# A change to a kernel

A Trainium2 kernel in raw Bass. Each change is traced through the code before it is run; then its result is given, and at the end why.

## The inputs

From the reference program:

~~~python
D_MODEL = 1024
BATCH = 1
SEQ = 1024
DEPTH = 1
HEAD = 64
RMS_EPS = 1e-6
A_WIDTH = D_MODEL
A_HEADS = A_WIDTH // HEAD
DECAY_LORA = 64
ICL_LORA = 64
GATE_LORA = 128
VRES_LORA = 32
A_COLS = 3 * A_WIDTH + DECAY_LORA + ICL_LORA + GATE_LORA
A_SPLITS = (A_WIDTH, 2 * A_WIDTH, 3 * A_WIDTH, 3 * A_WIDTH + DECAY_LORA, 3 * A_WIDTH + DECAY_LORA + ICL_LORA)
GN_EPS = 64e-5
DILATION_GROUPS = ((128, 1), (512, 4), (2048, 16))
B_HEADS_PER_GROUP = 4
B_HEADS = B_HEADS_PER_GROUP * len(DILATION_GROUPS)
B_WIDTH = B_HEADS * HEAD
B_OUT = B_HEADS_PER_GROUP * HEAD
B_COLS = 3 * B_WIDTH
DIL_BLOCK = 128
ROPE_THETA = 10000.0
C_WIDTH = D_MODEL
C_GROUPS = 8
C_CHUNK = 128
C_COLS = 2 * C_WIDTH
LN_EPS = 1e-5
N_BRANCHES = 3
GATE_COLS = N_BRANCHES * D_MODEL
IN_COLS = A_COLS + B_COLS + C_COLS + GATE_COLS
IN_SPLITS = (A_COLS, A_COLS + B_COLS, A_COLS + B_COLS + C_COLS)
N_GROUPS = 4
EXPERTS_PER_GROUP = 8
N_EXPERTS = N_GROUPS * EXPERTS_PER_GROUP
TOP_K = 2
~~~

The reference program's inputs, by name, type and shape:

~~~text
x: float32 [1, 1024, 1024]
norm_mix: float32 [1, 1024]
w_in: float32 [1, 1024, 10752]
mu_a: float32 [1, 3328]
w_decay0: float32 [1, 1024]
w_decay2: float32 [1, 64, 1024]
a0: float32 [1, 1024]
a2: float32 [1, 64, 1024]
g2: float32 [1, 128, 1024]
k_k: float32 [1, 1024]
k_a: float32 [1, 1024]
r_k: float32 [1, 16, 64]
lnx_w: float32 [1, 1024]
lnx_b: float32 [1, 1024]
vres_mu: float32 [0, 32]
vres_w1: float32 [0, 1024, 32]
vres_w2: float32 [0, 32, 1024]
vres_b: float32 [0, 1024]
sgu_ln_w: float32 [1, 1024]
sgu_ln_b: float32 [1, 1024]
sgu_ws: float32 [1, 8, 128, 128]
sgu_bs: float32 [1, 8, 128]
gate_b: float32 [1, 3, 1024]
w_pa: float32 [1, 1024, 1024]
w_pb: float32 [1, 256, 1024]
w_pc: float32 [1, 1024, 1024]
w_out: float32 [1, 1024, 1024]
norm_ffn: float32 [1, 1024]
router_grp: float32 [1, 1024, 4]
router_grp_b: float32 [1, 4]
router_exp: float32 [1, 1024, 32]
router_exp_b: float32 [1, 32]
moe_w1: float32 [1, 32, 1024, 512]
moe_w3: float32 [1, 32, 1024, 512]
moe_w2: float32 [1, 32, 512, 1024]
norm_final: float32 [1024]
~~~

## The kernel

This version passes the check below. Parts that the changes do not touch are left out, as marked.

~~~python
from contextlib import ExitStack
import concourse.bass as bass
from concourse import mybir
import numpy as np
F32 = mybir.dt.float32
I32 = mybir.dt.int32
U32 = mybir.dt.uint32
ALU = mybir.AluOpType
ACT = mybir.ActivationFunctionType
AX = mybir.AxisListType
ds = bass.ds
P = 128
T = 1024
D = 1024
KT = D // P
NT = T // P
HALF = 512
HEAD = 64
A_WIDTH = D
PAIRS = A_WIDTH // P
# ... lines 21 to 39 left out
B_OUT = B_GROUP_HEADS * HEAD
# ... lines 41 to 47 left out
RMS_EPS = 1e-6
# ... lines 49 to 53 left out
N_EXPERTS = N_GROUPS * PER_GROUP
FF = D // 2
# ... lines 56 to 61 left out
UNITS = WHOLE + (SMALL + 1) // 2
TOP_HALF = 2 * WHOLE + SMALL
MAX_EXTRA = 24
LIST_STEPS = 7
EXTRA_RUN = 4
RING = 10
# ... lines 68 to 72 left out
def unit_order():
# ... lines 74 to 78 left out
    middle = (len(halves) + 1) // 2
# ... lines 80 to 139 left out
class Steps:
    def __init__(self, sem, names, lead):
        self.sem, self.names, self.lead, self.seen = sem, names, lead, 0
    def start(self, engine):
        engine.sem_inc(self.sem, self.lead * len(self.names))
    def mark(self, name):
        assert self.names[self.seen % len(self.names)] == name, (name, self.names[self.seen % len(self.names)])
        self.seen += 1
        return self.sem
    def after(self, name, i=0):
        return (i + self.lead) * len(self.names) + self.names.index(name) + 1
class Kit:
    def __init__(self, nc, tag, ctx, cleared_later=None):
        self.nc, self.tag, self.ctx, self.cleared_later = nc, tag, ctx, cleared_later
    def sb(self, name, shape, dt=F32):
        return self.ctx.enter_context(self.nc.sbuf_tensor(f"{self.tag}_{name}", shape, dt))
    def ps(self, name, shape, dt=F32):
        return self.ctx.enter_context(self.nc.psum_tensor(f"{self.tag}_{name}", shape, dt))
    def sem(self, name):
        if self.cleared_later is not None:
            self.cleared_later.append(self.nc.alloc_semaphore(f"{self.tag}_{name}"))
            return self.cleared_later[-1]
        return self.ctx.enter_context(self.nc.semaphore(f"{self.tag}_{name}"))
    def steps(self, name, names, lead=1):
        return Steps(self.sem(name), names, lead)
def weight_columns(w, col, n):
    return w[:, ds(col, n)].rearrange("(k p) n -> p k n", p=P)
def norm_block(nc, k, x, table_rows, ident_d, hT, table, ident, xt, diag, junk, stat, warm, blank, rows, pp, next_loads, next_clears, next_products):
    x_in = [k.sem(f"x_in{t}") for t in range(NT)]
# ... lines 169 to 175 left out
    mean, rstd, scaled, moved = (k.sem(f"norm_{n}") for n in ("mean", "rstd", "scaled", "hT"))
    turned = k.sem("norm_turned")
    prow = pp[:, 4, 0:N_ROWS]
    def bank2(b):
        return pp[:, b:b + 2, :].rearrange("p a n -> p (a n)")
# ... lines 181 to 260 left out
def phase_rwkv(nc, x, table_rows, w_in, w_decay2, a2, g2, cd, hT, table, ident, ya_d, z_channel, z_token, blocks_g, blocks_t, blocks_n, w0, w0_in):
    marks = []
    with ExitStack() as ctx:
# ... lines 264 to 301 left out
        pp = k.ps("pp", [P, 8, HALF])
# ... lines 303 to 335 left out
        def bank2(b):
            return pp[:, b:b + 2, :].rearrange("p a n -> p (a n)")
# ... lines 338 to 409 left out
        xt = [flat[:, t * D:(t + 1) * D] for t in range(NT - 1)]
# ... lines 411 to 473 left out
        def _(pe):
# ... lines 475 to 593 left out
            def turn(p, j):
                if j == 0:
                    pe.wait_ge(PV["Kh"], p + 1)
                    pe.wait_ge(PV["Bh"], p + 1)
                    pe.wait_ge(PV["vadd"], p + 1)
                    if p:
                        pe.wait_ge(PV["Sf"], NCH * p)
                if j == 1:
                    pe.wait_ge(side_out, first_unit(p))
                if j >= 2:
                    pe.wait_ge(PA["TT"], 8 * p + j - 1)
                for a, x in enumerate((at, Kh, v, Bh)):
                    mm = pe.transpose(pp[:, turn_bank(j), a * P:(a + 1) * P], x[:, j * P:(j + 1) * P], ident[:, :])
                mm.then_inc(PM["turn"], 1)
# ... lines 608 to 923 left out
        def _(dve):
# ... lines 925 to 984 left out
                dve.tensor_tensor(kx[:, :], kx[:, :], pinv[:, :], ALU.mult).then_inc(PV["kt"], 1)
# ... lines 986 to 1025 left out
            def invert(p):
# ... lines 1027 to 1030 left out
                for i in range(1, GRID):
                    left = tb[:, 0:i, 0:i].rearrange("p s q -> p q s")
                    right = gb[:, 0:i, i:i + 1].rearrange("p s o -> p o s").to_broadcast([P, i, i])
# ... lines 1034 to 1084 left out
                dve.tensor_tensor(Tt[:, ms, :], Tt[:, ms, :], units(1), ALU.add).then_inc(PV["T4"], 1)
# ... lines 1086 to 1173 left out
def phase_qkv(nc, w_in, w_pc, w0, w0_in, z_u, z_v, ws, bs, ln_w, ln_b, cd, hT, ident, QK, VS, yC, y_extra, rows):
    with ExitStack() as ctx:
# ... lines 1176 to 1185 left out
        st = [k.sb(f"st{u}", [P, 2, 6]) for u in range(2)]
        ag = [k.sb(f"ag{u}", [P, 2]) for u in range(2)]
        rs = [k.sb(f"rs{u}", [P, 1]) for u in range(2)]
        pp = k.ps("pp", [P, 8, HALF])
# ... lines 1190 to 1196 left out
        proj = k.sem("proj")
# ... lines 1198 to 1210 left out
        V = {n: k.sem(f"dve_{n}") for n in ("sin", "cos", "rot", "stats", "mean", "eps", "rstd", "norm", "w", "b", "bias", "out")}
        block = ctx.enter_context(nc.Block())
        def bank2(b):
            return pp[:, b:b + 2, :].rearrange("p a n -> p (a n)")
# ... lines 1215 to 1423 left out
    for group, first, count, windows, blk in SEGMENTS:
        tiles += [(group, first + i, windows, blk) for i in range(max(count, 1))]
    return tiles
def phase_attend(nc, cd, scratch, z_gate, w_pc, ya_d, QK, VS, ident, table, yA, yB, yC, mT, w_pa, w_pb, wp0, wp0_in, w0_in):
    with ExitStack() as ctx:
# ... lines 1429 to 1446 left out
        pp = k.ps("pp", [P, 8, HALF])
# ... lines 1448 to 1460 left out
        V = {n: k.sem(f"dve_{n}") for n in ("mask", "max", "m", "neg", "rden", "O")}
# ... lines 1462 to 1493 left out
        def _(sp):
# ... lines 1495 to 1503 left out
            for r in range(ROUNDS):
# ... lines 1505 to 1509 left out
                if 2 <= r < 6:
                    part = slice(2 * (r - 2), 2 * (r - 1))
# ... lines 1512 to 1588 left out
        def _(act):
            def queries(r):
                for u, n, group, j, windows, blk in pair(r):
# ... lines 1592 to 1594 left out
                    act.activation(q[u][:, :, :], src.rearrange("p a r l -> p a (r l)"), ACT.Copy).then_inc(A["q"], 1)
            def gate(kt):
                act.wait_ge(gate_in[kt // 4], 16)
                act.activation(mT[:, kt, :], mT[:, kt, :], ACT.Sigmoid, bias=table[:, gate_c + kt:gate_c + kt + 1]).then_inc(gate_ok, 1)
            queries(0)
            for r in range(ROUNDS):
# ... lines 1601 to 1610 left out
                for u, n, group, j, windows, blk in pair(r):
                    act.wait_ge(PT, n + 1)
                    act.activation(by_bank(sm[u][:, :, 0:windows * P]), scores_of(u, windows), ACT.Copy).then_inc(A["PT"], 1)
# ... lines 1614 to 1619 left out
            act.activation(yB[:, :, :].rearrange("p c t -> p (c t)"), pp[:, 0:4, :].rearrange("p b n -> p (b n)"),
                           ACT.Copy).then_inc(CA, 1)
        @block.vector
        def _(dve):
# ... lines 1624 to 1630 left out
            for r in range(ROUNDS):
# ... lines 1632 to 1656 left out
                for u, n, group, j, windows, blk in pair(r):
                    dve.wait_ge(A["e"], H * n + H)
                    dve.reciprocal(mx[u][:, 2, :], ob[u][:, B_OUT + H:B_OUT + 2 * H]).then_inc(V["rden"], 1)
# ... lines 1660 to 1666 left out
            def link(ins):
                step[0] += 1
                ins.then_inc(CV, 1)
# ... lines 1670 to 1697 left out
def phase_merge(nc, z_gates, w_pa, w_pb, yA, yB, table, mT, w_out, wo, wo_in, wp0, wp0_in, spare):
    with ExitStack() as ctx:
        k = Kit(nc, "merge", ctx)
        Q = KT // 2
        HK = KT // 2
        zg = [k.sb(f"zg{u}", [P, 2, T]) for u in range(2)]
        wp = [wp0] + [k.sb(f"wp{u}", [P, KT + 2, P]) for u in range(1, 4)]
        T1, T2, T3, T4 = (spare[:, i // 2, (i % 2) * HK * HALF:(i % 2 + 1) * HK * HALF].rearrange("p (k n) -> p k n", k=HK) for i in range(4))
        Ss = [[spare[:, 2, (4 * u + i) * HALF:(4 * u + i + 1) * HALF].rearrange("p (k n) -> p k n", k=HK) for i in range(4)] for u in range(2)]
        m1, e1, e3 = ([spare[:, 3, (2 * i + u) * HALF:(2 * i + u + 1) * HALF] for u in range(2)] for i in range(3))
        pr = [spare[:, 3, (6 + b) * HALF:(7 + b) * HALF] for b in range(2)]
        pp = k.ps("pp", [P, 8, HALF])
# ... lines 1710 to 1713 left out
        m1_s = k.sem("m1_copied")
        V = k.sem("dve")
        block = ctx.enter_context(nc.Block())
        gate_b = ROWS["gate_b"][0]
        marks = {}
        def product(q, name):
            return len(MERGE_ORDER) * q + MERGE_ORDER.index(name) + 1
        def bank(q, name):
            return pp[:, (product(q, name) - 1) % 8, :]
        def corner(kt, lower):
            return wp[kt % 4][:, HK * lower:HK * lower + HK, :]
        def columns(h):
            return slice(h * HALF, (h + 1) * HALF)
        B11, B12, B21, B22 = (yA[:, HK * lower:HK * lower + HK, columns(h)] for lower in range(2) for h in range(2))
        @block.vector
        def _(dve):
            count = [0]
            def op(ins, name):
                count[0] += 1
                marks[name] = count[0]
                ins.then_inc(V, 1)
            def after(name):
                dve.wait_ge(V, marks[name])
            def weight_sums(q):
                a, b = 2 * q, 2 * q + 1
                s1, s2, s3, s4 = Ss[q % 2]
                dve.wait_ge(w_s[a % 4], 32 * (a // 4) + 32)
                dve.wait_ge(w_s[b % 4], 32 * (b // 4) + 32)
                if q >= 2:
                    dve.wait_ge(mm_done, product(q - 2, "M7"))
# ... lines 1744 to 1756 left out
            def gated_bank(bank, kt, h, b, name):
                dve.wait_ge(gates, 2 * kt + b + 1)
                if ("pr", b) in marks:
                    dve.wait_ge(V, marks["pr", b])
# ... lines 1761 to 1763 left out
                if (kt, h) in marks:
                    dve.wait_ge(V, marks[kt, h])
# ... lines 1766 to 1768 left out
            op(dve.tensor_tensor(T1, B12, B11, ALU.subtract), "T1")
            weight_sums(0)
            after("T1")
            op(dve.tensor_tensor(T2, B22, T1, ALU.subtract), "T2")
            op(dve.tensor_tensor(T3, B22, B12, ALU.subtract), "T3")
            after("T2")
            op(dve.tensor_tensor(T4, B21, T2, ALU.subtract), "T4")
            for q in range(Q):
                u, a, b = q % 2, 2 * q, 2 * q + 1
                dve.wait_ge(m1_s, q + 1)
                dve.wait_ge(mm_done, product(q, "M2"))
                if q >= 2:
                    after(f"addC21{q - 2}")
                op(dve.tensor_tensor(e3[u], m1[u], bank(q, "M2"), ALU.add), f"C11{q}")
                after(f"C11{q}")
                gated(e3[u], a, 0, 0, f"C11{q}")
                dve.wait_ge(mm_done, product(q, "M6"))
                if q >= 2:
                    after(f"addC12{q - 2}")
                op(dve.tensor_tensor(e1[u], m1[u], bank(q, "M6"), ALU.add), f"E1{q}")
                if q + 1 < Q:
                    weight_sums(q + 1)
                dve.wait_ge(mm_done, product(q, "M7"))
                after(f"E1{q}")
                after(f"addC11{q}")
                op(dve.tensor_tensor(e3[u], e1[u], bank(q, "M7"), ALU.add), f"E2{q}")
                after(f"E2{q}")
                op(dve.tensor_tensor(e1[u], e1[u], bank(q, "M5"), ALU.add), f"F{q}")
                op(dve.tensor_tensor(m1[u], e3[u], bank(q, "M5"), ALU.add), f"C22{q}")
                after(f"F{q}")
                op(dve.tensor_tensor(e1[u], e1[u], bank(q, "M3"), ALU.add), f"C12{q}")
# ... lines 1800 to 1803 left out
                for n in range(2):
                    dve.wait_ge(mm_done, product(q, f"PB{n}"))
                    gated_bank(bank(q, f"PB{n}"), a, n, 1, f"PB{n}{q}")
                dve.wait_ge(mm_done, product(q, "M4"))
                op(dve.tensor_tensor(e3[u], e3[u], bank(q, "M4"), ALU.add), f"C21{q}")
                after(f"C21{q}")
                gated(e3[u], b, 0, 0, f"C21{q}")
                for n in range(2, 4):
                    dve.wait_ge(mm_done, product(q, f"PB{n}"))
                    gated_bank(bank(q, f"PB{n}"), b, n - 2, 1, f"PB{n}{q}")
        @block.sync
        def _(sp):
            def weights(q):
                for kt in (2 * q, 2 * q + 1):
                    u = kt % 4
                    if q >= 2:
                        sp.wait_ge(mm_done, product(q - 2, "PB3"))
# ... lines 1821 to 1823 left out
            def gates_in(q):
                for u in range(2):
                    if q:
                        sp.wait_ge(V, marks[f"multPB{2 * u + 1}{q - 1}"])
# ... lines 1828 to 1832 left out
            sp.dma_start(wo, w_out.rearrange("(k p) n -> p k n", p=P)).then_inc(wo_in, 16)
# ... lines 1834 to 1837 left out
            sp.wait_ge(wo_in, 16)
        @block.tensor
        def _(pe):
            def claim(q, name):
                n = product(q, name) - 1 - 8
                if n >= 0:
                    pe.wait_ge(V, marks[LAST_READ[MERGE_ORDER[n % len(MERGE_ORDER)]] + str(n // len(MERGE_ORDER))])
                return bank(q, name)
            def multiply(q, name, left, right):
                out = claim(q, name)
                for c in range(HK):
                    mm = pe.matmul(out, left[:, c, :], right[:, c, :], start=c == 0, stop=c == HK - 1)
                mm.then_inc(mm_done, 1)
# ... lines 1851 to 1856 left out
            for q in range(Q):
                a, b = 2 * q, 2 * q + 1
                s1, s2, s3, s4 = Ss[q % 2]
                pe.wait_ge(w_s[a % 4], 32 * (a // 4) + 32)
                multiply(q, "M1", corner(a, 0), B11)
                pe.wait_ge(V, marks[f"S1{q}"])
                pe.wait_ge(V, marks["T1"])
                multiply(q, "M5", s1, T1)
                multiply(q, "M2", corner(a, 1), B21)
                pe.wait_ge(V, marks[f"S2{q}"])
                pe.wait_ge(V, marks["T2"])
                multiply(q, "M6", s2, T2)
                pe.wait_ge(V, marks[f"S4{q}"])
                multiply(q, "M3", s4, B22)
                pe.wait_ge(V, marks["T3"])
                multiply(q, "M7", s3, T3)
                branch_b(q, 0)
                branch_b(q, 1)
                pe.wait_ge(V, marks["T4"])
                pe.wait_ge(w_s[b % 4], 32 * (b // 4) + 32)
                multiply(q, "M4", corner(b, 1), T4)
# ... lines 1878 to 1880 left out
        def _(act):
# ... lines 1882 to 1885 left out
                    act.activation(zg[kt % 2][:, b, :], zg[kt % 2][:, b, :], ACT.Sigmoid, bias=table[:, col:col + 1]).then_inc(gates, 1)
            for q in range(Q):
                act.wait_ge(mm_done, product(q, "M1"))
                if q >= 2:
                    act.wait_ge(V, marks[f"addC22{q - 2}"])
# ... lines 1891 to 1898 stand in the diff
        wr = k.sb("wr", [P, KT, 40])
        rb = k.sb("rb", [P, 40])
        xt = [free[:, u, :] for u in range(2)]
        h2 = [free[:, 2 + u, :] for u in range(2)]
        hb = [free[:, 4 + u, :].rearrange("p (k n) -> p k n", k=KT) for u in range(2)]
        hot = free[:, 4:6, :].rearrange("p a n -> p (a n)").rearrange("p (j t n) -> p j t n", j=2, t=NT)
        junk = free[:, 6, :]
        ramp = free[:, 8, 0:2 * NT * (NB + 1)].rearrange("p (j t b) -> p j t b", j=2, t=NT)
        st = [k.sb(f"st{u}", [P, 4]) for u in range(2)]
        cst = {name: moe["lists"][name] if name in moe["lists"] else k.sb(name, [P, n]) for name, n in ROUTE_TABLES.items()}
        LG = k.sb("LG", [P, NT, 40])
# ... lines 1910 to 1927 left out
        over = moe["over"]
# ... lines 1929 to 1936 left out
        pp = k.ps("pp", [P, 8, HALF])
        x_in = [k.sem(f"x_in{u}") for u in range(2)]
# ... lines 1939 to 1942 left out
        proj = k.sem("proj")
        turned = k.sem("turned")
        logits = k.sem("logits")
        counted = k.sem("counted")
        ranked = k.sem("ranked")
        placed = k.sem("placed")
# ... lines 1949 to 1955 stand in the diff
        pos = pp[:, 7, 0:NT * N_EXPERTS].rearrange("p (t e) -> p t e", t=NT)
        tot = pp[:, 0, 0:N_EXPERTS]
# ... lines 1958 to 1970 stand in the diff
                marks[name] = step[0]
                ins.then_inc(C, 1)
                dve.wait_ge(C, step[0])
            def choose(t):
                if t == 0:
                    dve.wait_ge(in_s, 16 * (5 + tables))
                link(dve.max(g8[:, t, :], LG[:, t, 0:8]))
                link(dve.max_index(gi[:, t, :], g8[:, t, :], LG[:, t, 0:8]))
# ... lines 1979 to 1981 left out
                link(dve.tensor_tensor(em[:, t, :].rearrange("p (g e) -> p g e", g=4),
                                       LG[:, t, 8:40].rearrange("p (g e) -> p g e", g=4),
                                       wide(goh[:, t, :].unsqueeze(2), [P, 4, 8]), ALU.add))
                link(dve.max(e8[:, t, :], em[:, t, :]))
                link(dve.max_index(ei[:, t, :], e8[:, t, :], em[:, t, :]))
                link(dve.tensor_copy(ef[:, t, :], ei[:, t, 0:2]))
# ... lines 1988 to 2008 stand in the diff
                if t == 0:
                    dve.wait_ge(in_s, 16 * (5 + tables))
# ... lines 2011 to 2024 stand in the diff
            link(dve.tensor_scalar(key_col[0:E, :], tot_col[:, 0:1], float(E), cst["rank_col"][0:E, :], ALU.mult, ALU.add))
            link(dve.tensor_scalar(above[0:E, :], key[0:E, :], key_col[0:E, :], None, ALU.is_lt), "above")
            dve.wait_ge(ranked, 1)
            link(dve.tensor_copy(rank[:, :], rank_pp))
# ... lines 2029 to 2035 left out
            link(dve.tensor_tensor(exc[:, :], tot, cap[:, :], ALU.subtract))
            link(dve.tensor_tensor(cnt[:, :, :], wide(exc[:, :].unsqueeze(2), [P, E, 8]),
                                   wide(cst["thresholds"][:, :].unsqueeze(1), [P, E, 8]), ALU.is_gt))
# ... lines 2039 to 2041 left out
            link(dve.tensor_tensor(over[:, 2, :], over[:, 1, :], over[:, 0, :], ALU.subtract))
            link(dve.tensor_scalar(over[:, 3, :], over[:, 2, :], float(SLOTS), float(UNITS * SLOTS), ALU.mult, ALU.add))
            link(dve.tensor_tensor(over[:, 3, :], over[:, 3, :], cap[:, :], ALU.subtract))
# ... lines 2045 to 2075 left out
            link(dve.tensor_copy(unit_i[:, :], uf[:, :]))
# ... lines 2077 to 2080 left out
            link(dve.reciprocal(wts[:, 0, :], sums[:, :, 2]))
            link(dve.tensor_tensor(wts[:, 1, :], wts[:, 0, :], ex[:, :, 4], ALU.mult))
        @block.sync
        def _(sp):
            sp.dma_start(xt[0], x[0:P, :]).then_inc(x_in[0], 16)
            sp.dma_start(xt[1], x[P:2 * P, :]).then_inc(x_in[1], 16)
# ... lines 2087 to 2089 left out
            sp.dma_start(nf[:, :], norm_ffn.rearrange("k p -> (k p)").rearrange("(p k) -> p k", p=P)).then_inc(in_s, 16)
            sp.dma_start(rb[:, 0:4], rb_g.partition_broadcast(P)).then_inc(in_s, 16)
            sp.dma_start(rb[:, 8:40], rb_e.partition_broadcast(P)).then_inc(in_s, 16)
            for name in ROUTE_TABLES:
                sp.dma_start(cst[name][:, :], cd[name]).then_inc(in_s, 16)
# ... lines 2095 to 2103 stand in the diff
                    sp.wait_ge(A.sem, A.after("squares", t))
                    sp.dma_start(xt[u], x[(t + 2) * P:(t + 3) * P, :]).then_inc(x_in[u], 16)
            for u in range(2):
                sp.wait_ge(x2_out[u], 16 * NT // 2)
                sp.wait_ge(h2_out[u], 16 * NT // 2)
        @block.gpsimd
        def _(pool):
            pool.memset(wr[:, :, :], 0.0).then_inc(cleared, 1)
            pool.memset(rb[:, :], NEG).then_inc(cleared, 1)
            for u in range(2):
                pool.wait_ge(h2_out[u], 16 * NT // 2)
            pool.wait_ge(C, marks["tokens"])
            for n in range(2):
                pool.indirect_dma_start(moe["xg"][n][:, :], None, h2_d,
                                        bass.IndirectOffsetOnAxis(ap=tok_u[:, n:n + 1], axis=0)).then_inc(moe["x_s"][n], 16)
        @block.tensor
        def _(pe):
# ... lines 2121 to 2132 stand in the diff
            def logit(t):
# ... lines 2134 to 2140 stand in the diff
            def earlier(dst, ts):
                for i in ts:
                    pe.matmul(dst, cst["ones"][:, :], O[:, 2, i, :], start=i == 0, stop=False)
# ... lines 2144 to 2161 stand in the diff
            earlier(tot, range(NT - 1))
            for i in range(NT - 1):
                pe.matmul(tot_col, O[:, 2, i, :], cst["ones"][:, 0:N_EXPERTS], start=i == 0, stop=False)
            place(NT - 1)
            pe.matmul(tot_col, O[:, 2, NT - 1, :], cst["ones"][:, 0:N_EXPERTS], start=False, stop=True)
            pe.matmul(tot, cst["ones"][:, :], O[:, 2, NT - 1, :], start=False, stop=True).then_inc(counted, 1)
            pe.wait_ge(C, marks["above"])
# ... lines 2169 to 2173 left out
            for j in range(2):
                for t in range(NT):
                    pe.wait_ge(C, marks[f"hot{j}{t}"])
                    mm = pe.matmul(table_pp, hot[:, j, t, :], ramp[:, j, t, :], start=j + t == 0, stop=j == 1 and t == NT - 1)
            mm.then_inc(placed, 1)
            spin(TABLE_SPINS)
        @block.scalar
        def _(act):
# ... lines 2182 to 2195 stand in the diff
            act.activation(ex[:, :, :].rearrange("p t g -> p (t g)"), ex[:, :, :].rearrange("p t g -> p (t g)"),
                           ACT.Exp).then_inc(exps, 1)
def expert_loads():
    loads, last = [], {}
# ... lines 2200 to 2207 left out
def phase_experts(nc, moe, w_d, h2_d, y_d, x2_d, x2, nf, ident, tok_u, unit_i, extra_i, slot_u, wts, norm_final, out, spare):
    with ExitStack() as ctx:
# ... lines 2210 to 2217 left out
        st = k.sb("st", [P, NT, 4])
        pp = k.ps("pp", [P, 8, HALF])
# ... lines 2220 to 2230 left out
        place = {load: i for i, load in enumerate(loads)}
# ... lines 2232 to 2234 left out
        V = k.steps("more_dve", ["xT", "hid"], 2)
        Q = k.steps("more_pool", ["ix"], 2)
        nf_in, spread, summed, added, squares, mean, roots, rstd, scaled, stored = (
            k.sem(f"last_{n}") for n in ("nf_in", "spread", "summed", "added", "squares", "mean", "roots", "rstd", "scaled", "stored"))
# ... lines 2239 to 2245 left out
        def bank2(b):
            return pp[:, b:b + 2, :].rearrange("p a n -> p (a n)")
# ... lines 2248 to 2271 left out
        def _(sp):
# ... lines 2273 to 2282 left out
            sp.dma_start(x2[:, :, :], x2_d.rearrange("(t p) n -> p t n", p=P)).then_inc(x2_in, 16)
# ... lines 2284 to 2295 left out
            for t in range(NT):
                sp.wait_ge(scaled, t + 1)
                sp.dma_start(out[t * P:(t + 1) * P, :], x2[:, t, :]).then_inc(stored, 16)
            sp.wait_ge(stored, 16 * NT)
        @block.gpsimd
        def _(pool):
            for n in range(2, N):
                pool.wait_ge(turned, n - 1)
                pool.indirect_dma_start(xg[n % 2][:, :], None, h2_d,
                                        bass.IndirectOffsetOnAxis(ap=tok_u[:, BLOCK_OF[n]:BLOCK_OF[n] + 1], axis=0)).then_inc(x_s[n % 2], 16)
            Q.start(pool)
            pool.wait_ge(turned, N)
            def body(i):
                pool.wait_ge(M.sem, M.after("turn", i - 1))
                pool.tensor_copy(ix[:, :], tok_u[:, ds(i + UNITS, 1)]).then_inc(Q.mark("ix"), 1)
# ... lines 2311 to 2319 left out
            for t in range(NT):
                for j in range(2):
                    pool.indirect_dma_start(gathered[t][j], None, y_d,
                                            bass.IndirectOffsetOnAxis(ap=slot_u[:, j, t:t + 1], axis=0)).then_inc(y_in[t], 16)
        @block.tensor
        def _(pe):
            def turn(n):
                pe.wait_ge(x_s[n % 2], 16 * (n // 2) + 16)
                if n:
                    pe.wait_ge(xT_s, n)
                for kt in range(KT):
                    mm = pe.transpose(bank2(0)[:, kt * P:(kt + 1) * P], xg[n % 2][:, kt * P:(kt + 1) * P], ident[:, :])
                mm.then_inc(turned, 1)
# ... lines 2333 to 2349 left out
            def lower(n):
                landed(pe, "w2", n)
                pe.wait_ge(hidT_s, n + 1)
                if n:
                    pe.wait_ge(copied, n)
                many = len(RANKS[n])
                rows = P // many
                for c in range(2):
                    for j in range(FF // P):
                        for h in range(many):
                            at = slice(h * rows, h * rows + rows)
                            mm = pe.matmul(pp[at, 6 + c, :], hidT[:, j, at], weights("w2", n, h)[0][:, j, c * HALF:(c + 1) * HALF],
                                           start=j == 0, stop=j == FF // P - 1)
                mm.then_inc(down, 1)
# ... lines 2364 to 2385 left out
            def body(i):
# ... lines 2387 to 2389 left out
                mm.then_inc(M.mark("turn"), 1)
                pe.wait_ge(more_w, 32 * i + 32)
                pe.wait_ge(V.sem, V.after("xT", i))
                for name, w, bank in (("w1", more1, 2), ("w3", more3, 3)):
# ... lines 2394 to 2397 left out
                    mm.then_inc(M.mark(name), 1)
# ... lines 2399 to 2404 left out
                mm.then_inc(M.mark("w2"), 1)
# ... lines 2406 to 2420 left out
        def _(act):
            for n in range(N + 1):
# ... lines 2423 to 2427 left out
                if n:
# ... lines 2429 to 2432 left out
                    act.activation(yo[u][:, :], bank2(6), ACT.Copy).then_inc(copied, 1)
# ... lines 2434 to 2437 left out
            def body(i):
# ... lines 2439 to 2442 left out
                act.activation(act_h[:, :], pp[:, 2, :], ACT.Silu).then_inc(A.mark("silu"), 1)
                act.wait_ge(M.sem, M.after("w2", i))
                act.wait_ge(more_y, 16 * i + 16)
                act.activation(yo[0][:, :], bank2(6), ACT.Copy).then_inc(A.mark("y"), 1)
# ... lines 2447 to 2449 left out
            for t in range(NT):
                if t in PE_TILES:
                    act.wait_ge(summed, PE_TILES.index(t) + 1)
# ... lines 2453 to 2457 left out
                act.activation(junk, total, ACT.Square, accum_out=st[:, t, 0:1]).then_inc(squares, 1)
                act.wait_ge(mean, t + 1)
                act.activation(st[:, t, 2:3], st[:, t, 1:2], ACT.Sqrt).then_inc(roots, 1)
        @block.vector
        def _(dve):
            nf_all = nf[:, :].unsqueeze(2).to_broadcast([P, KT, P])
            def scale(n):
# ... lines 2465 to 2467 left out
                dve.tensor_tensor(xT[n % 2][:, :, :], bank2(0).rearrange("p (k n) -> p k n", k=KT), nf_all, ALU.mult).then_inc(xT_s, 1)
            def overflow_list():
                step = [0]
                def link(ins):
                    step[0] += 1
                    ins.then_inc(listed, 1)
# ... lines 2474 to 2482 left out
                link(dve.tensor_copy(moe["extra_i"][:, :], xf[:, :]))
            scale(0)
            overflow_list()
            for i, t in enumerate(PE_TILES):
                for j in range(2):
                    dve.tensor_scalar(diag[i][j], ident[:, :], wts[:, j, t:t + 1], None, ALU.mult).then_inc(spread, 1)
# ... lines 2489 to 2503 left out
            def body(i):
                dve.wait_ge(M.sem, M.after("turn", i))
                dve.tensor_tensor(xT[0][:, :, :], bank2(0).rearrange("p (k n) -> p k n", k=KT), nf_all, ALU.mult).then_inc(V.mark("xT"), 1)
                dve.wait_ge(M.sem, M.after("w3", i))
                dve.wait_ge(A.sem, A.after("silu", i))
                dve.tensor_tensor(hid[:, :], pp[:, 3, :], act_h[:, :], ALU.mult).then_inc(V.mark("hid"), 1)
            each(dve, body)
            def add(t):
                n = 2 * (t - sum(i < t for i in PE_TILES))
                dve.wait_ge(y_in[t], 32)
                for j in range(2):
                    dve.scalar_tensor_tensor(out=x2[:, t, :], in0=gathered[t][j], scalar=wts[:, j, t:t + 1], in1=x2[:, t, :],
                                             op0=ALU.mult, op1=ALU.add).then_inc(added, 1)
                    dve.wait_ge(added, n + j + 1)
            def normalise(t):
                dve.wait_ge(squares, t + 1)
                dve.tensor_scalar(st[:, t, 1:2], st[:, t, 0:1], 1.0 / D, RMS_EPS, ALU.mult, ALU.add).then_inc(mean, 1)
                dve.wait_ge(roots, t + 1)
                dve.reciprocal(st[:, t, 3:4], st[:, t, 2:3]).then_inc(rstd, 1)
                dve.wait_ge(rstd, t + 1)
                total = bank2(summed_bank(t)) if t in PE_TILES else x2[:, t, :]
                dve.scalar_tensor_tensor(out=x2[:, t, :], in0=total, scalar=st[:, t, 3:4], in1=gain, op0=ALU.mult, op1=ALU.mult).then_inc(scaled, 1)
# ... lines 2526 to 2536 left out
def program(nc, d, c, out):
    with ExitStack() as ctx:
        k = Kit(nc, "main", ctx)
        ident = k.sb("ident", [P, P])
        table = k.sb("table", [P, N_ROWS])
        slot_u = k.sb("slot_u", [P, 2, NT], U32)
        wts = k.sb("wts", [P, 2, NT])
        extra_i = k.sb("extra_i", [P, MAX_EXTRA + 1], I32)
        tok_u = k.sb("tok_u", [P, UNITS + MAX_EXTRA], U32)
        unit_i = k.sb("unit_i", [P, 1], I32)
        nf = k.sb("nf", [P, KT])
        with ExitStack() as mixers:
# ... lines 2549 to 2553 left out
            yAB = k.sb("yAB", [P, PAIRS + B_OUT // P, T])
            with ExitStack() as attention:
# ... lines 2556 to 2559 left out
                phase_qkv(nc, d["w_in"], d["w_pc"], wp0[:, 0:KT, :], w0_in, d["z_channel"][3 * D:, :], d["z_token"], d["sgu_ws"], d["sgu_bs"], d["sgu_ln_w"], d["sgu_ln_b"],
                          c, hT, ident, QK, VS, yC, d["y"][UNITS * SLOTS:, :], yAB)
                mT, yA, yB = hT, yAB[:, 0:PAIRS, :], yAB[:, PAIRS:, :]
                phase_attend(nc, c, d["attn"], d["z_channel"][2 * D:3 * D, :], d["w_pc"], d["ya"], QK, VS, ident, table, yA, yB, yC, mT, d["w_pa"], d["w_pb"], wp0, wp0_in, w0_in)
            with ExitStack() as weights:
                kw = Kit(nc, "moe", weights)
                own_ring = kw.sb("ring", [P, RING - 4, KT * FF])
                ring = [own_ring[:, s, :] for s in range(RING - 4)]
                ring += [mT[:, 4 * s:4 * s + 4, :].rearrange("p k n -> p (k n)") for s in range(2)]
                ring += [yAB[:, 4 * s:4 * s + 4, :].rearrange("p k n -> p (k n)") for s in range(2)]
                wo = own_ring[:, 4:6, :].rearrange("p s (k n) -> p (s k) n", n=D)
                wo_in = kw.sem("wo_in")
                phase_merge(nc, d["z_channel"], d["w_pa"], d["w_pb"], yA, yB, table, mT, d["w_out"], wo, wo_in, wp0, wp0_in, own_ring[:, 0:4, :])
                w_d = {"w1": d["moe_w1"], "w3": d["moe_w3"], "w2": d["moe_w2"]}
                moe = {"ring": ring, "extra_i": extra_i, "w_s": [kw.sem(f"w_s{s}") for s in range(RING)],
                       "x_s": [kw.sem(f"x_s{u}") for u in range(2)], "xg": [kw.sb(f"xg{u}", [P, D]) for u in range(2)]}
                moe["over"], moe["xf"] = kw.sb("over", [P, 5, N_EXPERTS]), kw.sb("xf", [P, MAX_EXTRA + 1])
                moe["lists"] = {name: kw.sb(name, [P, ROUTE_TABLES[name]]) for name in ("extra_ids", "expert_ids")}
                def fetch(engine, i):
                    w, rank = expert_loads()[0][i]
                    dst = ring[i].rearrange("p (k n) -> p k n", k=KT if w != "w2" else FF // P)
# ... lines 2581 to 2587 stand in the diff
    import concourse.bacc as bacc
    from concourse.bass_utils import run_bass_kernel_spmd as run
    nc = bacc.Bacc("TRN2", target_bir_lowering=False, num_devices=1)
    arrays, d, c = {}, {}, {}
    def give(name, a):
# ... lines 2593 to 2597 left out
    d["x"] = give("x", inputs["x"].reshape(T, D))
# ... lines 2599 to 2606 left out
    for name, shape in (("attn", (3, T, OUT_W)), ("x2", (T, D)), ("h2", (T, D)),
# ... lines 2608 to 2614 left out
~~~

## The check

Each version is built for the chip and then run in the instruction-level simulator with its race detector on. The run must end, and the outputs must be finite and agree with the reference within bounds. A version can fail by a data race, a semaphore race, a deadlock, NaN or inf, wrong values, a read of memory that it has not written, or a refusal by the build. The simulator fills memory that was never written with NaN and refuses most reads of bytes that still belong to an earlier tile.

## Change 1, to the kernel above

~~~diff
--- before.py
+++ after.py
@@ -1891,8 +1891,11 @@
                 act.activation(m1[q % 2], bank(q, "M1"), ACT.Copy).then_inc(m1_s, 1)
                 sigmoids(2 * q)
                 sigmoids(2 * q + 1)
+OUT_ORDER = ["M1", "M2", "M5", "M6", "M3", "M7", "M4"]
+OUT_LAST_READ = {"M1": "M1", "M2": "C11", "M5": "F", "M6": "E1", "M3": "C12", "M7": "E2", "M4": "C21"}
+OUT_PAIRS = 3
 def phase_out(nc, x, wr_g, wr_e, rb_g, rb_e, norm_ffn, cd, mT, wo, wo_in, free, ident, x2_d, h2_d, nf,
-              slot_u, wts, unit_i, extra_i, tok_u, moe):
+              slot_u, wts, unit_i, extra_i, tok_u, moe, sums_room):
     with ExitStack() as ctx:
         k = Kit(nc, "out", ctx)
         NB = UNITS + MAX_EXTRA
@@ -1949,7 +1952,10 @@
         exps = k.sem("exps")
         C = k.sem("routed")
         A = k.steps("act", ["squares", "root"], 2)
-        V = k.steps("dve", ["x2", "mean", "rstd", "h2", "hb", "logits"], 2)
+        V = {n: k.sem(f"dve_{n}") for n in ("x2", "mean", "rstd", "h2", "hb", "logits")}
+        blocks = k.sem("blocks")
+        parts = k.sem("parts")
+        m1_s = k.sem("m1_copied")
         block = ctx.enter_context(nc.Block())
         marks = {}
         tables = len(ROUTE_TABLES)
@@ -1958,13 +1964,23 @@
         tot_col = pp[0:N_EXPERTS, 2, 0:N_EXPERTS]
         rank_pp = pp[:, 3, 0:N_EXPERTS]
         table_pp = pp[:, 1, 0:NB + 1]
+        HK = KT // 2
+        T1, T2, T3, T4 = (sums_room[:, i // 2, (i % 2) * HK * HALF:(i % 2 + 1) * HK * HALF].rearrange("p (k n) -> p k n", k=HK) for i in range(4))
+        s1, s2, s3, s4 = (free[:, 7 + 2 * (i // 2), (i % 2) * HALF:(i % 2 + 1) * HALF].rearrange("p (k n) -> p k n", k=HK) for i in range(4))
+        m1, e1, f1 = (k.sb(n, [P, HALF]) for n in ("m1", "e1", "f1"))
+        B11, B12, B21, B22 = (wo[:, HK * lower:HK * lower + HK, h * HALF:(h + 1) * HALF] for lower in range(2) for h in range(2))
         def bank2(b):
             return pp[:, b:b + 2, :].rearrange("p a n -> p (a n)")
+        def product(q, name):
+            return len(OUT_ORDER) * q + OUT_ORDER.index(name) + 1
+        def block_bank(q, name):
+            return pp[:, (product(q, name) - 1) % 4, :]
+        def corner(t, lower):
+            return mT[:, HK * lower:HK * lower + HK, t * P:(t + 1) * P]
         def wide(ap, shape):
             return ap.to_broadcast(shape)
         @block.vector
         def _(dve):
-            V.start(dve)
             step = [0]
             def link(ins, name=None):
                 step[0] += 1
@@ -1988,21 +2004,77 @@
                 for j in range(2):
                     link(dve.tensor_scalar(O[:, j, t, :], cst["expert_ids"][:, :], ef[:, t, j:j + 1], None, ALU.is_equal))
                 link(dve.tensor_tensor(O[:, 2, t, :], O[:, 0, t, :], O[:, 1, t, :], ALU.add), f"chosen{t}")
+            count = [0]
+            def op(ins, name):
+                count[0] += 1
+                marks[name] = count[0]
+                ins.then_inc(parts, 1)
+            def after(name):
+                dve.wait_ge(parts, marks[name])
+            def columns(h):
+                return slice(h * HALF, (h + 1) * HALF)
+            def token_sums(q, names):
+                a, b = 2 * q, 2 * q + 1
+                for name in names:
+                    if q:
+                        dve.wait_ge(blocks, product(q - 1, {"S1": "M5", "S2": "M6", "S3": "M7", "S4": "M3"}[name]))
+                    if name == "S1":
+                        op(dve.tensor_tensor(s1, corner(b, 0), corner(b, 1), ALU.add), f"S1{q}")
+                    elif name == "S2":
+                        after(f"S1{q}")
+                        op(dve.tensor_tensor(s2, s1, corner(a, 0), ALU.subtract), f"S2{q}")
+                    elif name == "S3":
+                        op(dve.tensor_tensor(s3, corner(a, 0), corner(b, 0), ALU.subtract), f"S3{q}")
+                    else:
+                        after(f"S2{q}")
+                        op(dve.tensor_tensor(s4, corner(a, 1), s2, ALU.subtract), f"S4{q}")
+            def add(x, part, name):
+                op(dve.tensor_tensor(x, x, part, ALU.add), name)
+                after(name)
+            def upper(q):
+                xa = xt[0]
+                dve.wait_ge(x_in[0], 16 * q + 16)
+                dve.wait_ge(m1_s, q + 1)
+                add(xa[:, columns(0)], m1[:, :], f"X11{q}")
+                dve.wait_ge(blocks, product(q, "M2"))
+                add(xa[:, columns(0)], block_bank(q, "M2"), f"C11{q}")
+            def middle(q):
+                xa = xt[0]
+                dve.wait_ge(blocks, product(q, "M6"))
+                op(dve.tensor_tensor(e1[:, :], m1[:, :], block_bank(q, "M6"), ALU.add), f"E1{q}")
+                after(f"E1{q}")
+                op(dve.tensor_tensor(f1[:, :], e1[:, :], block_bank(q, "M5"), ALU.add), f"F{q}")
+                after(f"F{q}")
+                add(xa[:, columns(1)], f1[:, :], f"X12{q}")
+                dve.wait_ge(blocks, product(q, "M3"))
+                dve.tensor_tensor(xa[:, columns(1)], xa[:, columns(1)], block_bank(q, "M3"), ALU.add).then_inc(V["x2"], 1)
+            def lower(q):
+                xb = xt[1]
+                dve.wait_ge(x_in[1], 16 * q + 16)
+                add(xb[:, columns(1)], f1[:, :], f"X22{q}")
+                add(xb[:, columns(0)], e1[:, :], f"X21{q}")
+                dve.wait_ge(blocks, product(q, "M7"))
+                add(xb[:, columns(1)], block_bank(q, "M7"), f"C22{q}")
+                add(xb[:, columns(0)], block_bank(q, "M7"), f"E2{q}")
+                dve.wait_ge(blocks, product(q, "M4"))
+                dve.tensor_tensor(xb[:, columns(0)], xb[:, columns(0)], block_bank(q, "M4"), ALU.add).then_inc(V["x2"], 1)
             def residual(t):
                 u = t % 2
                 dve.wait_ge(x_in[u], 16 * (t // 2) + 16)
-                dve.wait_ge(proj, t + 1)
-                dve.tensor_tensor(xt[u], bank2(2 * u), xt[u], ALU.add).then_inc(V.mark("x2"), 1)
+                dve.wait_ge(proj, t - 2 * OUT_PAIRS + 1)
+                dve.tensor_tensor(xt[u], bank2(2 - 2 * u), xt[u], ALU.add).then_inc(V["x2"], 1)
+            def norm(t):
+                u = t % 2
                 dve.wait_ge(A.sem, A.after("squares", t))
-                dve.tensor_scalar(st[u][:, 1:2], st[u][:, 0:1], 1.0 / D, RMS_EPS, ALU.mult, ALU.add).then_inc(V.mark("mean"), 1)
+                dve.tensor_scalar(st[u][:, 1:2], st[u][:, 0:1], 1.0 / D, RMS_EPS, ALU.mult, ALU.add).then_inc(V["mean"], 1)
                 dve.wait_ge(A.sem, A.after("root", t))
-                dve.reciprocal(st[u][:, 3:4], st[u][:, 2:3]).then_inc(V.mark("rstd"), 1)
-                dve.wait_ge(V.sem, V.after("rstd", t))
+                dve.reciprocal(st[u][:, 3:4], st[u][:, 2:3]).then_inc(V["rstd"], 1)
+                dve.wait_ge(V["rstd"], t + 1)
                 if t >= 2:
                     dve.wait_ge(h2_out[u], 16 * (t // 2))
                     dve.wait_ge(turned, t - 1)
                 dve.tensor_scalar(h2[u].rearrange("t (k p) -> t k p", k=KT), xt[u].rearrange("t (p k) -> t k p", k=KT),
-                                  st[u][:, 3:4], None, ALU.mult).then_inc(V.mark("h2"), 1)
+                                  st[u][:, 3:4], None, ALU.mult).then_inc(V["h2"], 1)
             def logit(t):
                 u = t % 2
                 dve.wait_ge(turned, t + 1)
@@ -2011,14 +2083,45 @@
                 if t >= 2:
                     dve.wait_ge(logits, t - 1)
                 dve.tensor_tensor(hb[u], bank2(4).rearrange("p (k n) -> p k n", k=KT),
-                                  nf[:, :].unsqueeze(2).to_broadcast([P, KT, P]), ALU.mult).then_inc(V.mark("hb"), 1)
+                                  nf[:, :].unsqueeze(2).to_broadcast([P, KT, P]), ALU.mult).then_inc(V["hb"], 1)
                 dve.wait_ge(logits, t + 1)
-                dve.tensor_tensor(LG[:, t, :], pp[:, 6, 64 * u:64 * u + 40], rb[:, :], ALU.add).then_inc(V.mark("logits"), 1)
-                dve.wait_ge(V.sem, V.after("logits", t))
-            for t in range(NT):
-                residual(t)
+                dve.tensor_tensor(LG[:, t, :], pp[:, 6, 64 * u:64 * u + 40], rb[:, :], ALU.add).then_inc(V["logits"], 1)
+                dve.wait_ge(V["logits"], t + 1)
+            def follow(t):
                 logit(t)
                 choose(t)
+            dve.wait_ge(wo_in, 16)
+            token_sums(0, ("S1",))
+            op(dve.tensor_tensor(T1, B12, B11, ALU.subtract), "T1")
+            token_sums(0, ("S2",))
+            after("T1")
+            op(dve.tensor_tensor(T2, B22, T1, ALU.subtract), "T2")
+            token_sums(0, ("S4", "S3"))
+            op(dve.tensor_tensor(T3, B22, B12, ALU.subtract), "T3")
+            after("T2")
+            op(dve.tensor_tensor(T4, B21, T2, ALU.subtract), "T4")
+            for q in range(OUT_PAIRS):
+                a, b = 2 * q, 2 * q + 1
+                upper(q)
+                if q:
+                    follow(a - 2)
+                    follow(b - 2)
+                middle(q)
+                norm(a)
+                lower(q)
+                if q + 1 < OUT_PAIRS:
+                    token_sums(q + 1, ("S1",))
+                norm(b)
+                if q + 1 < OUT_PAIRS:
+                    token_sums(q + 1, ("S2", "S4", "S3"))
+            follow(NT - 4)
+            residual(NT - 2)
+            norm(NT - 2)
+            follow(NT - 3)
+            follow(NT - 2)
+            residual(NT - 1)
+            norm(NT - 1)
+            follow(NT - 1)
             E = N_EXPERTS
             dve.wait_ge(counted, 1)
             link(dve.scalar_tensor_tensor(out=key[:, :], in0=tot, scalar=float(E), in1=cst["rank_key"][:, :], op0=ALU.mult, op1=ALU.add))
@@ -2095,9 +2198,9 @@
             for t in range(NT):
                 u = t % 2
                 rows = slice(t * P, t * P + P)
-                sp.wait_ge(V.sem, V.after("x2", t))
+                sp.wait_ge(V["x2"], t + 1)
                 sp.dma_start(x2_d[rows, :], xt[u]).then_inc(x2_out[u], 16)
-                sp.wait_ge(V.sem, V.after("h2", t))
+                sp.wait_ge(V["h2"], t + 1)
                 sp.dma_start(h2_d[rows, :], h2[u]).then_inc(h2_out[u], 16)
                 if t + 2 < NT:
                     sp.wait_ge(x2_out[u], 16 * (t // 2) + 16)
@@ -2121,12 +2224,26 @@
             pe.wait_ge(wo_in, 16)
             def project(t, h, kts):
                 for kt in kts:
-                    mm = pe.matmul(pp[:, 2 * (t % 2) + h, :], mT[:, kt, t * P:(t + 1) * P],
+                    mm = pe.matmul(pp[:, 2 - 2 * (t % 2) + h, :], mT[:, kt, t * P:(t + 1) * P],
                                    wo[:, kt, h * HALF:(h + 1) * HALF], start=kt == 0, stop=kt == KT - 1)
                 return mm
+            def multiply(q, name, left, right):
+                n = product(q, name) - 1 - 4
+                if n >= 0:
+                    read = OUT_LAST_READ[OUT_ORDER[n % len(OUT_ORDER)]]
+                    if read == "M1":
+                        pe.wait_ge(m1_s, n // len(OUT_ORDER) + 1)
+                    elif read in ("C12", "C21"):
+                        pe.wait_ge(V["x2"], 2 * (n // len(OUT_ORDER)) + (1 if read == "C12" else 2))
+                    else:
+                        pe.wait_ge(parts, marks[f"{read}{n // len(OUT_ORDER)}"])
+                for c in range(HK):
+                    mm = pe.matmul(block_bank(q, name), left[:, c, :], right[:, c, :], start=c == 0, stop=c == HK - 1)
+                mm.then_inc(blocks, 1)
             def turn(t):
-                pe.wait_ge(V.sem, V.after("h2", t))
-                pe.wait_ge(V.sem, V.after("hb", t - 1))
+                pe.wait_ge(V["h2"], t + 1)
+                if t:
+                    pe.wait_ge(V["hb"], t)
                 for kt in range(KT):
                     mm = pe.transpose(bank2(4)[:, kt * P:(kt + 1) * P], h2[t % 2][:, kt * P:(kt + 1) * P], ident[:, :])
                 mm.then_inc(turned, 1)
@@ -2134,7 +2251,7 @@
                 u = t % 2
                 if t == 0:
                     pe.wait_ge(in_s, 16 * (5 + tables))
-                pe.wait_ge(V.sem, V.after("hb", t))
+                pe.wait_ge(V["hb"], t + 1)
                 for kt in range(KT):
                     mm = pe.matmul(pp[:, 6, 64 * u:64 * u + 40], hb[u][:, kt, :], wr[:, kt, :], start=kt == 0, stop=kt == KT - 1)
                 mm.then_inc(logits, 1)
@@ -2144,18 +2261,52 @@
             def place(t):
                 pe.wait_ge(C, marks[f"chosen{t}"])
                 return pe.matmul(pos[:, t, :], cst["before"][:, :], O[:, 2, t, :], start=t == 0, stop=True)
-            for t in range(NT):
-                pe.wait_ge(V.sem, V.after("x2", t - 2))
+            def chosen(t):
+                earlier(pos[:, t, :], range(t))
+                place(t)
+            for q in range(OUT_PAIRS):
+                a, b = 2 * q, 2 * q + 1
+                multiply(q, "M1", corner(a, 0), B11)
+                if q:
+                    logit(a - 2)
+                multiply(q, "M2", corner(a, 1), B21)
+                if q:
+                    turn(b - 2)
+                pe.wait_ge(parts, marks[f"S1{q}"])
+                pe.wait_ge(parts, marks["T1"])
+                multiply(q, "M5", s1, T1)
+                if q:
+                    logit(b - 2)
+                    chosen(a - 2)
+                pe.wait_ge(parts, marks[f"S2{q}"])
+                pe.wait_ge(parts, marks["T2"])
+                multiply(q, "M6", s2, T2)
+                if q:
+                    chosen(b - 2)
+                pe.wait_ge(parts, marks[f"S4{q}"])
+                multiply(q, "M3", s4, B22)
+                pe.wait_ge(parts, marks[f"S3{q}"])
+                pe.wait_ge(parts, marks["T3"])
+                multiply(q, "M7", s3, T3)
+                pe.wait_ge(parts, marks["T4"])
+                multiply(q, "M4", corner(b, 1), T4)
+                turn(a)
+            for t in range(2 * OUT_PAIRS, NT):
+                if t % 2:
+                    pe.wait_ge(parts, marks[f"E1{OUT_PAIRS - 1}"])
+                    pe.wait_ge(V["x2"], 2 * OUT_PAIRS)
+                else:
+                    pe.wait_ge(parts, marks[f"E2{OUT_PAIRS - 1}"])
+                    pe.wait_ge(V["x2"], 2 * OUT_PAIRS - 1)
                 project(t, 0, range(KT))
-                if t >= 1:
-                    turn(t - 1)
+                logit(t - 2)
+                turn(t - 1)
                 project(t, 1, range(3))
-                if t >= 1:
+                chosen(t - 2)
+                if t == NT - 1:
                     logit(t - 1)
                 project(t, 1, range(3, KT)).then_inc(proj, 1)
-                if t >= 1:
-                    earlier(pos[:, t - 1, :], range(t - 1))
-                    place(t - 1)
+            chosen(NT - 2)
             turn(NT - 1)
             earlier(pos[:, NT - 1, :], range(NT - 1))
             logit(NT - 1)
@@ -2182,14 +2333,23 @@
             A.start(act)
             for t in range(NT):
                 u = t % 2
-                act.wait_ge(V.sem, V.after("x2", t))
+                if t % 2 == 0 and t // 2 < OUT_PAIRS:
+                    act.wait_ge(blocks, product(t // 2, "M1"))
+                    if t:
+                        act.wait_ge(parts, marks[f"E1{t // 2 - 1}"])
+                    act.activation(m1[:, :], block_bank(t // 2, "M1"), ACT.Copy).then_inc(m1_s, 1)
+                act.wait_ge(V["x2"], t + 1)
                 act.wait_ge(A.sem, A.after("squares", t - 1))
                 act.activation(junk, xt[u], ACT.Square, accum_out=st[u][:, 0:1]).then_inc(A.mark("squares"), 1)
-                act.wait_ge(V.sem, V.after("mean", t))
+                act.wait_ge(V["mean"], t + 1)
                 act.activation(st[u][:, 2:3], st[u][:, 1:2], ACT.Sqrt).then_inc(A.mark("root"), 1)
-                if t < 4:
+                if t < 2:
                     moe["fetch"](act, t)
-            act.wait_ge(proj, NT)
+                if t == 2 * OUT_PAIRS - 1:
+                    act.wait_ge(blocks, product(OUT_PAIRS - 1, "M4"))
+                    for i in range(2, 4):
+                        moe["fetch"](act, i)
+            act.wait_ge(proj, NT - 2 * OUT_PAIRS)
             for i in range(4, STATIC_LOADS):
                 moe["fetch"](act, i)
             act.wait_ge(C, marks["exponents"])
@@ -2581,7 +2741,7 @@
                     engine.dma_start(dst, w_d[w][rank].rearrange("(p k) n -> p k n", p=P)).then_inc(moe["w_s"][i], 16)
                 moe["fetch"] = fetch
                 phase_out(nc, d["x"], d["router_grp"], d["router_exp"], d["router_grp_b"], d["router_exp_b"], d["norm_ffn"], c,
-                          mT, wo, wo_in, yAB, ident, d["x2"], d["h2"], nf, slot_u, wts, unit_i, extra_i, tok_u, moe)
+                          mT, wo, wo_in, yAB, ident, d["x2"], d["h2"], nf, slot_u, wts, unit_i, extra_i, tok_u, moe, own_ring[:, 2:4, :])
                 phase_experts(nc, moe, w_d, d["h2"], d["y"], d["x2"], mT, nf, ident, tok_u, unit_i, extra_i, slot_u, wts, d["norm_final"], out,
                               yAB[:, PAIRS:, :])
 def kernel(**inputs):
~~~

### Trace

1. Hunks in order.
- New constants `OUT_ORDER` (7 products), `OUT_LAST_READ` and `OUT_PAIRS = 3`. `phase_out` gains `sums_room`.
- `V` turns from one `Steps` object into six semaphores. `blocks`, `parts` and `m1_s` are added.
- New views: T1..T4 in `sums_room`, s1..s4 in `free` rows 7 and 9. New tiles `m1`, `e1`, `f1`, and products in banks 0 to 3.
- The vector stream gets the sums, `upper`, `middle`, `lower`, `residual` for tiles 6 and 7, `norm`, `follow`, and a new order.
- The sync waits are renamed to counts.
- The tensor stream gets `multiply`, swapped `project` banks, and a new interleaving of `logit`, `turn` and `chosen`.
- The scalar stream copies M1 to `m1`. Ring loads 2 and 3 move later, and the `proj` wait becomes 2.
- The caller passes `own_ring[:, 2:4, :]`.

2. Is the algebra right? With A11, A12 = `corner(a, 0)`, `corner(a, 1)` and A21, A22 = `corner(b, 0)`, `corner(b, 1)`: s1 = A21+A22, s2 = s1-A11, s3 = A11-A21, s4 = A12-s2. T1 = B12-B11, T2 = B22-T1, T3 = B22-B12, T4 = B21-T2. Tile a receives M1+M2 on the left and M1+M6+M5+M3 on the right. Tile b receives M1+M6+M7+M4 on the left and M1+M6+M5+M7 on the right. Since T4 has its sign reversed, adding M4 is correct. All four blocks agree with the seven-product scheme.

3. Do the new views fit? Each T takes 4*512 = 2048 elements, two to a ring row of 4096, so rows 2 and 3 are filled. Each s takes 512 elements, two to a row of 1024. `yAB` has 8+2 = 10 rows, so row 9 exists. Printed users of `free` are rows 0-6 and 8. Lines 1910 to 1927 are left out and might name others. Loads 0 and 1 go to ring rows 0 and 1. Loads 2 and 3 wait for `product(2, "M4")` = 21, after every matmul that reads a T. Loads from 4 on wait for `proj` 2, which tiles 6 and 7 supply.

4. Space: `m1`, `e1` and `f1` add 3*2 KiB per partition. The phase total cannot be formed from the printed lines, but the merge phase held 16 KiB of `zg` and 15 KiB of `wp`, neither of which is live here. No refusal is visible.

5. Are product banks reused safely? Product n takes bank (n-1)%4 and waits for the last reader of product n-4.
- q=0: M3 (5) waits for `m1_s` 1, M7 (6) for C110, M4 (7) for F0.
- q=1: M1 (8) waits for E10, M2 (9) for `V["x2"]` 1, M5 (10) for E20, M6 (11) for `V["x2"]` 2.
- q=2: products 15 to 21 use banks 2, 3, 0, 1, 2, 3, 0. `project(6)` uses banks 2 and 3 and waits for E22 and x2 5, covering M7 and M3. `project(7)` uses banks 0 and 1 and waits for E12 and x2 6, covering M6 and M4.

The reads are closed. Each four-matmul group starts with `start=c == 0` and is alone in its bank.

6. First pair, run by hand. The tensor stream issues M1 and M2 and, with S1, T1, S2, T2 and S4 marked, M5, M6 and M3, then M7 and M4. It ends with `turn(0)`, which waits for `V["h2"]` 1. Vector `upper(0)` takes `m1_s` 1 and `blocks` 2. `middle(0)` takes 4 and 5 and gives x2 = 1. `norm(0)` gets squares and root from scalar and gives h2 = 1. `lower(0)` takes 6 and 7, both issued ahead of `turn(0)`. `token_sums(1, ("S1",))`, `norm(1)` and the remaining sums follow. Nothing blocks here: `blocks` ends at 7, h2 at 2 and hb at 0.

7. Second pair. What does each stream need at its start?
Tensor order: `multiply(q, "M1", corner(a, 0), B11)`, then `if q: logit(a - 2)`, then `multiply(q, "M2", corner(a, 1), B21)`.
M1 of q=1 has E10 behind it, so it runs and `blocks` becomes 8. `logit(0)` in this stream begins, apart from `in_s`, with `pe.wait_ge(V["hb"], t + 1)`, so it needs hb = 1.
Who increments hb? Only `.then_inc(V["hb"], 1)` in the vector stream's `logit(t)`, reached through `follow(t)`.
Vector order at q=1: `upper(q)`, then `if q: follow(a - 2)`.
Inside `upper(1)`: `x_in[0]` at 32 and `m1_s` at 2 are met, the latter by scalar at t=2 with blocks 8 and E10. Next comes `dve.wait_ge(blocks, product(q, "M2"))`, with product(1, "M2") = 7+1+1 = 9.
`blocks` is 8. The ninth increment is on M2, which stands behind `logit(0)` in the tensor stream. `logit(0)` needs hb 1, which stands behind `upper(1)` in the vector stream. The two wait on each other.

8. Can the cycle be escaped? Could hb be raised beforehand? `V.start(dve)` was removed and the new `V` is a dictionary of semaphores with no starting increment, so hb begins at 0. Could M2 overtake? The wait is an instruction in the tensor stream itself, and the Trainium skill's PSUM and TensorE pages have matmuls start and complete in program order, with only weight loads pulled ahead. Could vector skip? Its queue is strict FIFO. Could another increment lift `blocks` to 9? Only `mm.then_inc(blocks, 1)` in `multiply` adds to it, once per product. No escape is printed.

9. Do the other engines help? Scalar at t=2 copies M1 and waits for x2 = 3, which `middle(1)` gives after the blocked point. Sync at t=2 also waits for x2 3. Pool waits for `h2_out` in full. All depend on the blocked pair.

10. Remaining places. `m1` is rewritten only after `E1{q-1}`, and the X11 read is earlier. `e1` and `f1` are rewritten by the engine that read them, behind `after` waits. Bank 6 is rewritten by tensor `logit(t)` only after hb t+1, which follows vector's read of logits t-1. `tot` in bank 0 is written after `turn(NT - 1)`, hence after `residual(7)`. None of these faults before the cycle.

11. Weighing. Arithmetic, banks, ring reuse and buffers close on the printed lines. The cycle at q=1 holds on every schedule: tensor sits at `logit(0)` for hb 1 with `blocks` at 8, and vector sits in `upper(1)` for `blocks` 9 with hb at 0. No earlier race or refusal was found. The forecast is that the run never ends.

Verdict before the run: it deadlocks (chance of passing: 3 in 100).

### Result

The version deadlocked.

~~~text
DeadlockException: Deadlock detected!
simulate(): machine quiescent with 41 timeline(s) still parked — deadlock:
  core 0 I-13928: parked on SemWait { wait: SyncWait { sync_type: semaphore, id: 211, ant_name: Some("out_blocks"), wait_mode: sem_ge_imm, wait_value: Some(9), wait_reg: None }, receive_overhead_ns: 7 }
  core 0 I-14448: parked on SemWait { wait: SyncWait { sync_type: semaphore, id: 205, ant_name: Some("out_dve_x2"), wait_mode: sem_ge_imm, wait_value: Some(3), wait_reg: None }, receive_overhead_ns: 0 }
  core 0 I-14493: parked on SemWait { wait: SyncWait { sync_type: semaphore, id: 194, ant_name: Some("out_h2_out0"), wait_mode: sem_ge_imm, wait_value: Some(64), wait_reg: None }, receive_overhead_ns: 8 }
  core 0 I-14558: parked on SemWait { wait: SyncWait { sync_type: semaphore, id: 209, ant_name: Some("out_dve_hb"), wait_mode: sem_ge_imm, wait_value: Some(1), wait_reg: None }, receive_overhead_ns: 29 }
[cut]
~~~

## Trying a fix

Step 7 found this: `out_blocks` at 9 is vector's M2 wait in `upper(1)`, `out_dve_hb` at 1 is tensor's `logit(0)`; x2 3 and `h2_out0` 64 follow. M2 must precede `logit(a - 2)`, which vector feeds only after `upper(q)`; the same swap covers q=2.

~~~diff
--- before.py
+++ after.py
@@ -2268,8 +2268,7 @@
                 a, b = 2 * q, 2 * q + 1
                 multiply(q, "M1", corner(a, 0), B11)
+                multiply(q, "M2", corner(a, 1), B21)
                 if q:
                     logit(a - 2)
-                multiply(q, "M2", corner(a, 1), B21)
-                if q:
                     turn(b - 2)
                 pe.wait_ge(parts, marks[f"S1{q}"])
~~~

At q=1 M2 needs only x2 at 1, and at q=2 only x2 at 3, both given earlier. `blocks` then reaches 9 and 16, `upper(q)` ends, and `follow` raises hb for `logit(a - 2)` and `logit(b - 2)`. The tail for tiles 6 and 7 also closes when followed wait by wait. Product numbers and banks stay the same. What remains is a race or a wrong value resting on left-out lines that the deadlock hid. Chance of passing: 86 in 100.

The patched version passed the check.

The run confirms that, with `multiply(q, "M2", ...)` ahead of `logit(a - 2)`, the phase ends with right values in the simulator; the patched version was not run on a chip. The patch cures the fault and adds no wait. It gives up the router step between M1 and M2 in the tensor stream. The vector stream is another place to mend: `follow(a - 2)` could go ahead of the M2 wait in `upper(q)` (traced).

## Why change 1 failed

The rule comes from the code: a wait cannot be met by an increment queued behind a wait that depends on it. Before the change both streams kept one order: vector ran `logit(t)` ahead of the next tile's `proj` wait, and tensor ran `logit(t - 1)` ahead of that tile's `proj` increment. Both waits sit in fixed instruction streams and `blocks` has no other source, so a chip would hang too (not run).

The trace in hindsight. The forecast was right, by the real cause. Steps 7 and 8 decided it and hold, step 8 by rightly testing the removed `V.start(dve)` and other increments as escapes. Step 3 rested partly on left-out lines for other users of `free`, and step 4 on a total that could not be formed. The first version already reached the simulator, so the build had accepted its space and the doubt of step 4 was settled. The patched version passed with the banks, sums and ring reuse of steps 2, 3, 5 and 10 unchanged, which settles the doubt of step 3 for the simulator only.

To carry over. When a change interleaves two chains of work on two or more engines, walk both instruction streams from the first trip that has the extra calls, and check that each wait's increment does not stand behind a wait on the other engine that needs this stream's later work.
